# A change to a kernel

A Trainium2 kernel in raw Bass. Each change is traced through the code before it is run; then its result is given, and at the end why.

## The inputs

From the reference program:

~~~python
D_MODEL = 2048
BATCH = 1
SEQ = 256
DEPTH = 2
HEAD_DIM = 128
N_HEADS = D_MODEL // HEAD_DIM
MIX_WIDTH = N_HEADS * HEAD_DIM
N_SB_HEADS = N_HEADS // 2
N_FOX_HEADS = N_HEADS - N_SB_HEADS
SB_WIDTH = N_SB_HEADS * HEAD_DIM
FOX_WIDTH = N_FOX_HEADS * HEAD_DIM
P_IN = 3 * SB_WIDTH + 4 * FOX_WIDTH + N_FOX_HEADS
D_FF = (11 * D_MODEL) // 4
N_EXPERTS = 8
TOP_K = 2
D_FF_EXPERT = D_MODEL // 2
BLOCK_Q = 128
N_QUERY_CHUNKS = 8
NORM_EPS = 1e-6
kernel_name = "hybrid_stickbreak_fox_moe_trunk"
_drawn_inputs = setup_inputs
def setup_inputs(seed: int = 0) -> dict:
    key = jax.random.key(seed)
    ks = jax.random.split(key, 20)
    n_dense = (DEPTH + 1) // 2
    n_moe = DEPTH // 2
    nrm = jax.random.normal
    f32 = jnp.float32
    def gain(k, shape):
        return 1.0 + 0.02 * nrm(k, shape, f32)
    return {
        "x": nrm(ks[0], (BATCH, SEQ, D_MODEL), f32),
        "attn_norm": gain(ks[1], (DEPTH, D_MODEL)),
        "w_in": nrm(ks[2], (DEPTH, D_MODEL, P_IN), f32) * D_MODEL ** -0.5,
        "b_forget": 0.1 * nrm(ks[3], (DEPTH, N_FOX_HEADS), f32),
        "fox_q_norm": gain(ks[4], (DEPTH, HEAD_DIM)),
        "fox_k_norm": gain(ks[5], (DEPTH, HEAD_DIM)),
        "sb_out_norm": gain(ks[6], (DEPTH, SB_WIDTH)),
        "fox_out_norm": gain(ks[7], (DEPTH, FOX_WIDTH)),
        "w_out": nrm(ks[8], (DEPTH, MIX_WIDTH, D_MODEL), f32) * MIX_WIDTH ** -0.5,
        "ffn_norm": gain(ks[9], (DEPTH, D_MODEL)),
        "dense_w_gate": nrm(ks[10], (n_dense, D_MODEL, D_FF), f32) * D_MODEL ** -0.5,
        "dense_w_up": nrm(ks[11], (n_dense, D_MODEL, D_FF), f32) * D_MODEL ** -0.5,
        "dense_w_down": nrm(ks[12], (n_dense, D_FF, D_MODEL), f32) * D_FF ** -0.5,
        "router_w": nrm(ks[13], (n_moe, D_MODEL, N_EXPERTS), f32) * D_MODEL ** -0.5,
        "moe_w_gate": nrm(ks[14], (n_moe, N_EXPERTS, D_MODEL, D_FF_EXPERT), f32) * D_MODEL ** -0.5,
        "moe_w_up": nrm(ks[15], (n_moe, N_EXPERTS, D_MODEL, D_FF_EXPERT), f32) * D_MODEL ** -0.5,
        "moe_w_down": nrm(ks[16], (n_moe, N_EXPERTS, D_FF_EXPERT, D_MODEL), f32) * D_FF_EXPERT ** -0.5,
        "final_norm": gain(ks[17], (D_MODEL,)),
    }
def setup_inputs(seed=0):
    import zlib
    import numpy as np
    out = dict(_drawn_inputs(seed))
    spreads = {}
    factors = {'fox_q_norm': 7.249, 'fox_k_norm': 4.584, 'fox_out_norm': 2.913, 'final_norm': 2.826}
    for name, (base, spread) in spreads.items():
        noise = np.random.default_rng([zlib.crc32(name.encode()), seed]).standard_normal(out[name].shape)
        drawn = base * np.exp(spread * noise) if base else spread * noise
        out[name] = __import__('jax').numpy.asarray(drawn.astype(out[name].dtype))
    for name, factor in factors.items():
        out[name] = (out[name] * factor).astype(out[name].dtype)
    return out
~~~

## The kernel

This version passes the check below. Parts that the changes do not touch are left out, as marked.

~~~python
from contextlib import ExitStack
import concourse.bass as bass
from concourse import mybir
F32 = mybir.dt.float32
F32R = mybir.dt.float32r
U32 = mybir.dt.uint32
ALU = mybir.AluOpType
ACT = mybir.ActivationFunctionType
AX = mybir.AxisListType
P = 128
COLS = 512
BLOCKS = 2
UNIT_CHUNKS = 2
# ... lines 14 to 16 left out
POOL_UNIT = 3
LEAD = 3
# ... lines 19 to 22 left out
class Own:
    def __init__(self):
# ... lines 25 to 30 stand in the diff
    def leave(self, trips):
        assert self.n - self.start == self.per, (self.n, self.start, self.per)
        self.n, self.i = self.start + self.per * trips, None
def lin(const, per=0, i=None):
    return const if i is None else i * per + const
def trunk(nc, x, attn_norm, w_in, b_forget, fox_q_norm, fox_k_norm, sb_out_norm, fox_out_norm, w_out,
          ffn_norm, dense_w_gate, dense_w_up, dense_w_down, router_w, moe_w_gate, moe_w_up, moe_w_down,
          final_norm, out):
    D = x.shape[2]
    DEPTH = w_in.shape[0]
    CH = D // P
    HEADS = sb_out_norm.shape[1] // P
    W = sb_out_norm.shape[1]
    EXPERTS = router_w.shape[2]
    F_EXP = moe_w_gate.shape[3]
# ... lines 46 to 48 left out
    GC = COLS // P
    JOB_UNITS = CH // UNIT_CHUNKS
    jobs = []
# ... lines 52 to 55 left out
    NJ = len(jobs)
    PROJ_UNITS = NJ * JOB_UNITS
    out_units = []
    for c in (0, 2):
# ... lines 60 to 65 stand in the diff
    for q in range(4):
        steps.setdefault(quad_start[q], []).append(("qk", q, 0))
# ... lines 68 to 71 left out
    GROUPS = [dense_w_gate.shape[2] // COLS, EXPERTS * F_EXP // COLS]
    UP_UNITS, DOWN_UNITS = JOB_UNITS, GC // UNIT_CHUNKS
# ... lines 74 to 77 left out
    HALVES = F_EXP // COLS
    M0 = ffn_start[1]
    DOWN0 = 2 * HALVES * UP_UNITS
# ... lines 81 to 84 left out
    down_end = {DOWN0 + n: c for n, (c, k) in enumerate(down_units) if k == HALVES * DOWN_UNITS - 1}
    put_at = {u + 2 if c < NCOL - 1 else u: c for u, c in down_end.items()}
    pick_at = {DOWN0 + 3: 0, DOWN0 + 6: 1, DOWN0 + 9: 2, PASS_UNITS - 1: 3}
# ... lines 88 to 101 stand in the diff
            return ctx.enter_context(nc.sbuf_tensor(name, shape, dt))
        def sem(name):
            return ctx.enter_context(nc.semaphore(name))
# ... lines 105 to 108 left out
        a_hi = sb("a_hi", [P, CH, BLOCKS * P], F32R)
        a_lo = sb("a_lo", [P, CH, BLOCKS * P], F32R)
# ... lines 111 to 120 left out
        q_nat, k_nat, v_nat, g_nat = (nat[:, n] for n in range(4))
        silu, hid = nat[:, 1], nat[:, 2]
        silu1, hid1 = nat[:, 2, 0], nat[:, 3, 0]
        eg = sb("eg", [P, BLOCKS, COLS])
# ... lines 125 to 127 left out
        ident = sb("ident", [P, P])
        ones = sb("ones", [P, P])
        tri_ge = sb("tri_ge", [P, P])
        tri_le = sb("tri_le", [P, P])
# ... lines 132 to 134 left out
        thin_hi = sb("thin_hi", [P, 3, CH, HEADS], F32R)
        thin_lo = sb("thin_lo", [P, 3, CH, HEADS], F32R)
        thin = eg[:, 0, 0:3 * P].rearrange("p (t c n) -> p t c n", t=3, c=CH)
        rows = eg[:, 1, 0:P]
        NG_ATT, NG_FFN, NG_HEAD, NG_QK = 0, 2 * CH, 4 * CH, 4 * CH + 4 * HEADS
# ... lines 140 to 152 stand in the diff
        rl = sm[:, 128:132]
        lg, gts, eq = (sm[:, 136 + 16 * n:152 + 16 * n].rearrange("p (b n) -> p b n", b=2) for n in range(3))
# ... lines 155 to 179 left out
        ncT = sb("ncT", [HEADS, BLOCKS * P])
        acc = ctx.enter_context(nc.psum_tensor("acc", [P, 2, BLOCKS, COLS], F32))
        X = ctx.enter_context(nc.psum_tensor("X", [P, 4, COLS], F32))
        loaded = [sem(f"loaded{s}") for s in range(RAW_SLOTS)]
        hi_ready = sem("hi_ready")
        lo_ready = sem("lo_ready")
# ... lines 186 to 198 stand in the diff
        r_ready = sem("r_ready")
        xn_ready = sem("xn_ready")
        xnT_ps = sem("xnT_ps")
        a_hi_ready = sem("a_hi_ready")
        a_ready = sem("a_ready")
        f_ps = sem("f_ps")
        f_x = sem("f_x")
        f_ln = sem("f_ln")
        f_log = sem("f_log")
        c_ps = sem("c_ps")
        c_ready = sem("c_ready")
        g_exp = sem("g_exp")
# ... lines 211 to 232 left out
        o_normed = sem("o_normed")
        oT_ps = sem("oT_ps")
# ... lines 235 to 240 stand in the diff
        ranks_ps = sem("ranks_ps")
        table_ready = sem("table_ready")
# ... lines 243 to 258 left out
        hT_hi = sem("hT_hi")
        hT_ready = sem("hT_ready")
# ... lines 261 to 273 stand in the diff
                slot = tile % RAW_SLOTS
                if i is not None or tile >= RAW_SLOTS:
# ... lines 276 to 278 left out
                              src.rearrange("(c p) n -> p c n", p=P)).then_inc(loaded[slot], 16)
            def load_wide(tile, w, col, per=0, i=None):
# ... lines 281 to 287 stand in the diff
                    load_wide(tile + j * CH // GC, w_in[layer], slice(col, col + COLS))
                for n, (c, u) in enumerate(out_units):
# ... lines 290 to 345 left out
        def _(pool):
# ... lines 347 to 357 left out
            pool.affine_select(out=tri_le[:], in_=ones[:], compare_op=ALU.is_ge, fill=0.0, base=0,
                               pattern=[[1, P]], channel_multiplier=-1).then_inc(consts, 1)
            for at in (0, 2 * P):
                pool.affine_select(out=sb_off[:, at:at + P], in_=sb_off[:, at:at + P], compare_op=ALU.is_gt,
                                   fill=-1.0, base=0, pattern=[[1, P]], channel_multiplier=-1).then_inc(consts, 1)
                pool.affine_select(out=fx_neg[:, at:at + P], in_=fx_neg[:, at:at + P], compare_op=ALU.is_ge,
                                   fill=NEG, base=0, pattern=[[-1, P]], channel_multiplier=1).then_inc(consts, 1)
            pool.affine_select(out=onehot[:], in_=onehot[:], compare_op=ALU.not_equal, fill=1.0, base=0,
                               pattern=[[-1, HEADS], [0, P]], channel_multiplier=1).then_inc(consts, 1)
            def low_parts(u, per, i):
                pool.wait_ge(hi_ready, lin(u + 1, per, i))
                low_ready(pool, u - 1, per, i)
                nc.gpsimd.tensor_tensor(w_lo[:, u % SPLIT_SLOTS],
                                        raw[:, (u // TILE_UNITS) % RAW_SLOTS, u % TILE_UNITS],
                                        w_hi[:, u % SPLIT_SLOTS].bitcast(F32), ALU.subtract).then_inc(pool_ready, 1)
# ... lines 373 to 378 stand in the diff
            for q in range(4):
                pool.wait_ge(n_hi_ready, q + 1)
                nc.gpsimd.tensor_tensor(n_lo[:, :, q * COLS:(q + 1) * COLS], nat[:, 2 + q % 2],
                                        n_hi[:, :, q * COLS:(q + 1) * COLS].bitcast(F32), ALU.subtract)\
                  .then_inc(n_lo_ready, 1)
# ... lines 384 to 391 stand in the diff
            own = Own()
            def split_hi(u, per=0, i=None):
                slot = u % SPLIT_SLOTS
                tile = u // TILE_UNITS
                if u % TILE_UNITS == 0:
                    act.wait_ge(loaded[tile % RAW_SLOTS],
                                lin(16 * (tile // RAW_SLOTS + 1), 16 * per // (TILE_UNITS * RAW_SLOTS), i))
                if i is not None or u >= SPLIT_SLOTS:
                    act.wait_ge(used, lin(u - SPLIT_SLOTS + 1, per, i))
                nc.scalar.activation(w_hi[:, slot], raw[:, tile % RAW_SLOTS, u % TILE_UNITS], ACT.Copy)\
                  .then_inc(hi_ready, 1)
            def rsqrt_guess(y, s, n, scale, signal):
                nc.scalar.activation(y, s, ACT.Ln, bias=epsc[:, 0:1], scale=scale).then_inc(act_own, 1)
                act.wait_ge(act_own, own.up())
# ... lines 406 to 411 stand in the diff
                rsqrt_guess(rr, ss, 2, 1.0 / D, ss_ready)
            def input_hi(n, quarter):
                act.wait_ge(xnT_ps, 4 * n + quarter + 1)
# ... lines 415 to 420 left out
            for l in range(DEPTH):
                for src, at, n in ((attn_norm, NG_ATT + l * CH, CH), (ffn_norm, NG_FFN + l * CH, CH),
                                   (sb_out_norm, NG_HEAD + 2 * l * HEADS, HEADS),
                                   (fox_out_norm, NG_HEAD + (2 * l + 1) * HEADS, HEADS)):
                    act.dma_start(rows[at:at + n, :], src[l].rearrange("(c p) -> c p", p=P)).then_inc(small_in, 16)
# ... lines 426 to 442 stand in the diff
                if layer:
                    act.wait_ge(free[0], att_uses[layer])
# ... lines 445 to 450 stand in the diff
                for u in range(ATT_UNITS):
                    split_hi(U0 + u + LEAD)
# ... lines 453 to 459 stand in the diff
                        nc.scalar.activation(fl, fl, ACT.Exp, scale=-1.0).then_inc(act_own, 1)
                        act.wait_ge(act_own, own.up())
                        nc.scalar.activation(fl, fl, ACT.Ln, bias=1.0).then_inc(f_ln, 1)
                    if j < NJ and last:
# ... lines 464 to 466 left out
                        if what == "q":
                            act.wait_ge(used, U0 + u + 1)
                            if quad == 3:
                                act.wait_ge(free[(j - 1) % 2], att_uses[layer] + (j - 1) // 2 + 1)
                            if quad < 2:
                                nc.scalar.activation(q_nat, pair, ACT.Copy).then_inc(free[j % 2], 1)
                            else:
                                nc.scalar.activation(q_nat, pair, ACT.Copy).then_inc(q_done, 1)
# ... lines 475 to 531 left out
                act.wait_ge(free[0], ffn_uses[layer])
                act.wait_ge(free[1], ffn_uses[layer])
                norm_guess(2 * L + 1)
                for quarter in range(2 if L == 0 else 4):
                    input_hi(2 * L + 1, quarter)
                if L == 1:
# ... lines 538 to 545 stand in the diff
                                         X[:, 0:2].rearrange("p a n -> p (a n)"), ACT.Copy).then_inc(hT_hi, 1)
                for u in range(UP_UNITS):
# ... lines 548 to 580 left out
            with act.Fori(0, passes) as i:
                for u in range(PASS_UNITS):
# ... lines 583 to 593 left out
                    if u in down_end:
                        c = down_end[u]
                        act.wait_ge(used, lin(M0 + u + 1, PASS_UNITS, i))
                        if c >= 2:
                            act.wait_ge(y_ps, lin(c - 1, NCOL, i))
                        nc.scalar.activation(y_h[:, c % 2], acc[:, 0, c % 2], ACT.Copy).then_inc(y_hi_ready, 1)
# ... lines 600 to 606 left out
            rsqrt_guess(rr, ss, 2, 1.0 / D, ss_ready)
        @block.vector
# ... lines 609 to 615 stand in the diff
                nc.vector.tensor_tensor(w_lo[:, slot], raw[:, (u // TILE_UNITS) % RAW_SLOTS, u % TILE_UNITS],
                                        w_hi[:, slot].bitcast(F32), ALU.subtract).then_inc(lo_ready, 1)
            def refine(y, s, x_, t_, scale, guessed, value):
                nc.vector.tensor_scalar(x_, s, scale, EPS, ALU.mult, ALU.add).then_inc(dve_own, 1)
                own.up()
                dve.wait_ge(guessed, value)
                nc.vector.tensor_tensor(t_, y, y, ALU.mult).then_inc(dve_own, 1)
                dve.wait_ge(dve_own, own.up())
                nc.vector.tensor_tensor(t_, t_, x_, ALU.mult).then_inc(dve_own, 1)
                dve.wait_ge(dve_own, own.up())
                nc.vector.tensor_scalar(t_, t_, -0.5, 1.5, ALU.mult, ALU.add).then_inc(dve_own, 1)
                dve.wait_ge(dve_own, own.up())
                nc.vector.tensor_tensor(y, y, t_, ALU.mult).then_inc(dve_own, 1)
                dve.wait_ge(dve_own, own.up())
            def input_lo(n, quarter):
                for k in range(4 * quarter, 4 * quarter + 4):
# ... lines 632 to 634 left out
                    nc.vector.scalar_tensor_tensor(
                        out=a_lo[:, k, :], in0=X[:, bank, (k % 2) * 256:(k % 2) * 256 + 256],
                        scalar=gain[:, g:g + 1], in1=a_hi[:, k, :].bitcast(F32), op0=ALU.mult,
                        op1=ALU.subtract).then_inc(a_ready, 1)
            def norm(n):
                dve.wait_ge(ss_ready, n + 1)
                refine(rr, ss, xx, tt, 1.0 / D, ss_ready, n + 1)
                def rows_quarter(quarter):
                    if quarter >= 2:
                        dve.wait_ge(xnT_ps, 4 * n + quarter - 1)
                    for b in range(BLOCKS):
                        ins = nc.vector.tensor_scalar(xn[:, quarter % 2, b], h[:, b, quarter * COLS:(quarter + 1) * COLS],
                                                      rr[:, b:b + 1], None, ALU.mult)
                    ins.then_inc(xn_ready, 1)
# ... lines 649 to 654 stand in the diff
                    nc.vector.tensor_scalar(gq[:], gain[:, NG_QK:NG_QK + 2], SCALE, None, ALU.mult)
                for quarter in range(2):
                    input_lo(n, quarter)
                    rows_quarter(quarter + 2)
            def wide(ap, n):
                return ap.rearrange("p (n o) -> p n o", o=1).broadcast_to([P, n, P])
            def add_to_h(c, s, end):
# ... lines 662 to 672 stand in the diff
                norm(2 * L)
                for u in range(ATT_UNITS):
                    split_lo(U0 + u + LEAD)
# ... lines 676 to 693 stand in the diff
                        pair = acc[:, j % 2]
                        use = att_uses[layer] + j // 2 + 1
                        if what == "k":
                            dve.wait_ge(used, U0 + u + 1)
                            if quad < 2:
                                nc.vector.tensor_copy(k_nat, pair).then_inc(free[j % 2], 1)
                            else:
                                nc.vector.tensor_copy(k_nat, pair).then_inc(k_done, 1)
                        if quad >= 2 and what in "qk":
                            dve.wait_ge(free[j % 2], use)
                            nc.vector.reduce_sum(kss, eg[:].rearrange("p b (h n) -> p (b h) n", n=P), AX.X)\
# ... lines 705 to 713 stand in the diff
                        dve.wait_ge(sq_sum, n + 1)
                        refine(kr, kss, hx, ht, 1.0 / P, sq_r, n + 1)
                        v = (q_nat if what == "q" else k_nat).rearrange("p b (h n) -> p (b h) n", n=P)
                        nc.vector.tensor_tensor(v, v, wide(kr, 8), ALU.mult).then_inc(q_done if what == "q" else k_done, 1)
# ... lines 718 to 804 left out
                if L == 1:
                    input_lo(3, 2)
                    input_lo(3, 3)
# ... lines 808 to 823 stand in the diff
                    nc.vector.tensor_tensor(o_lo[:, 0:GC].rearrange("p c n -> p (c n)"),
                                            X[:, 0:2].rearrange("p a n -> p (a n)"),
                                            o_hi[:, 0:GC].rearrange("p c n -> p (c n)").bitcast(F32),
                                            ALU.subtract).then_inc(hT_ready, 1)
                for u in range(UP_UNITS):
# ... lines 829 to 835 stand in the diff
                        split_lo(F1 + u + LEAD, GROUP_UNITS, i)
                        if u == UP_UNITS - 1:
# ... lines 838 to 845 stand in the diff
                    own.leave(NG - 1)
# ... lines 847 to 856 left out
            for q in range(4):
                if q >= 2:
                    dve.wait_ge(n_lo_ready, q - 1)
                for b in range(BLOCKS):
                    ins = nc.vector.scalar_tensor_tensor(out=nat[:, 2 + q % 2, b],
                                                         in0=h[:, b, q * COLS:(q + 1) * COLS], scalar=rr[:, b:b + 1],
                                                         in1=gain_row[:, q * COLS:(q + 1) * COLS], op0=ALU.mult,
# ... lines 864 to 870 stand in the diff
                own.up()
# ... lines 872 to 951 left out
            with dve.Fori(0, passes) as i:
                own.enter(i, OWN_DVE_PASS)
                for u in range(PASS_UNITS):
                    split_lo(M0 + u + LEAD, PASS_UNITS, i)
# ... lines 956 to 967 stand in the diff
                        dve.wait_ge(used, lin(M0 + u + 1, PASS_UNITS, i))
                        dve.wait_ge(free[0], lin(ffn_uses[1] + half + 1, 4, i))
                        dve.wait_ge(slot_ready, i + 1)
                        nc.vector.scalar_tensor_tensor(out=hid1, in0=acc[:, 0, 1], scalar=slot_gate, in1=silu1,
                                                       op0=ALU.mult, op1=ALU.mult).then_inc(free[1], 1)
                    if u in turn_at:
                        dve.wait_ge(hT_hi, lin(GROUPS[0] + turn_at[u] + 1, HALVES, i))
                        at = slice(turn_at[u] * GC, turn_at[u] * GC + GC)
                        nc.vector.tensor_tensor(hT_l[:, at].rearrange("p c n -> p (c n)"), X[:, 0],
                                                hT_h[:, at].rearrange("p c n -> p (c n)").bitcast(F32),
                                                ALU.subtract).then_inc(hT_ready, 1)
# ... lines 979 to 1000 left out
        def _(pe):
            def products(lhs_hi, lhs_lo, k0, s, first, last, u, per=0, i=None):
                slot = u % SPLIT_SLOTS
                low_ready(pe, u, per, i)
                for c in range(UNIT_CHUNKS):
                    for b in range(BLOCKS):
                        hi = lhs_hi[:, k0 + c, b * P:(b + 1) * P]
                        lo = lhs_lo[:, k0 + c, b * P:(b + 1) * P]
                        dst = acc[:, s, b]
# ... lines 1010 to 1014 left out
            def turn_input(n, quarter):
                pe.wait_ge(xn_ready, 4 * n + quarter + 1)
                if quarter >= 2:
                    pe.wait_ge(a_ready, CH * n + 4 * (quarter - 1))
                for k in range(4):
                    for b in range(BLOCKS):
                        bank = 2 * (quarter % 2) + k // 2
# ... lines 1022 to 1038 stand in the diff
                U0 = layer_start[layer]
                turn_input(2 * L, 0)
# ... lines 1041 to 1043 left out
                for u in range(ATT_UNITS):
                    if u < PROJ_UNITS:
                        j, ju = u // JOB_UNITS, u % JOB_UNITS
                        s, use = j % 2, att_uses[layer] + j // 2
                        if ju == 0 and use > 0:
                            pe.wait_ge(free[s], use)
                        if j == 0:
                            if ju in (2, 4):
                                turn_input(2 * L, ju // 2 + 1)
                            pe.wait_ge(a_ready, CH * 2 * L + UNIT_CHUNKS * (ju + 1))
                        first, last, lhs, k0 = ju == 0, ju == JOB_UNITS - 1, (a_hi, a_lo), UNIT_CHUNKS * ju
                    else:
                        c, ju = out_units[u - PROJ_UNITS]
                        s, use = c % 2, att_uses[layer] + NJ // 2 + c // 2
                        if ju == 0:
                            pe.wait_ge(free[s], use)
                        if c == 0:
                            pe.wait_ge(oT_ready, 8 * L + ju + 1)
# ... lines 1062 to 1078 stand in the diff
                        if name == "qk":
                            if fx:
                                pe.wait_ge(q_done, 4 * L + 2 * (q - 2) + 2)
                                pe.wait_ge(k_done, 4 * L + 2 * (q - 2) + 2)
                            else:
                                jq = 3 * q
                                pe.wait_ge(free[jq % 2], att_uses[layer] + jq // 2 + 1)
                                pe.wait_ge(free[(jq + 1) % 2], att_uses[layer] + (jq + 1) // 2 + 1)
# ... lines 1087 to 1132 left out
                        elif name == "values":
# ... lines 1134 to 1136 left out
                            for a in range(2):
                                v = v_nat[:, :, (2 * p + a) * P:(2 * p + a + 1) * P]
                                lo, hi_ = a * P, (2 + a) * P
# ... lines 1140 to 1149 left out
                F0, G0, A0, NG = ffn_start[layer], groups_before[layer], ffn_uses[layer], GROUPS[layer]
# ... lines 1151 to 1186 left out
                with pe.Fori(0, NG - 1) as i:
# ... lines 1188 to 1192 left out
                    down_jobs(0, True, F1 + 2 * UP_UNITS, 1, i)
                F2 = F1 + GROUP_UNITS * (NG - 1)
# ... lines 1195 to 1204 stand in the diff
            nc.tensor.matmul(X[:, 0, EXPERTS:2 * EXPERTS], tri_le[:], both_e[:, 1], start=False, stop=True)
            nc.tensor.matmul(X[:, 0, 2 * EXPERTS:3 * EXPERTS], ones[:], both_e[:, 0], start=True, stop=False)
# ... lines 1207 to 1221 left out
            def pass_products(lhs_hi, lhs_lo, k0, s, first, last, u, i):
                slot = u % SPLIT_SLOTS
                low_ready(pe, M0 + u, PASS_UNITS, i)
                for c in range(UNIT_CHUNKS):
                    hi, lo, dst = lhs_hi[:, k0 + c], lhs_lo[:, k0 + c], acc[:, 0, s]
# ... lines 1227 to 1301 left out
~~~

## The check

Each version is built for the chip and then run in the instruction-level simulator with its race detector on. The run must end, and the outputs must be finite and agree with the reference within bounds. A version can fail by a data race, a semaphore race, a deadlock, NaN or inf, wrong values, a read of memory that it has not written, or a refusal by the build. The simulator fills memory that was never written with NaN and refuses most reads of bytes that still belong to an earlier tile.

## Change 1, to the kernel above

~~~diff
--- before.py
+++ after.py
@@ -25,6 +25,8 @@
         self.n, self.i, self.per = 0, None, 0
     def up(self):
         self.n += 1
+        return self.n if self.i is None else self.i * self.per + self.n
+    def now(self):
         return self.n if self.i is None else self.i * self.per + self.n
     def enter(self, i, per):
         self.i, self.per, self.start = i, per, self.n
@@ -60,6 +62,7 @@
         for cc, us in ((c, range(6)), (c + 1, range(6)), (c, (6, 7)), (c + 1, (6, 7))):
             out_units += [(cc, u) for u in us]
     ATT_UNITS = PROJ_UNITS + len(out_units)
+    F_AT = 2 * JOB_UNITS
     quad_start = [(1 + max(j for j in range(NJ) if jobs[j][0] == q)) * JOB_UNITS for q in range(4)]
     PAIR_STEPS = (("scores", 0, 0), ("second", 3, 2), ("values", 5, 3), ("turn", 8, 5))
     steps = {}
@@ -88,14 +91,16 @@
     turn_at = {2 * UP_UNITS + 1: 0, DOWN0 + 1: 1}
     MAX_PASSES = EXPERTS + (2 * BLOCKS * P - EXPERTS) // P
     TABLE = 16
-    OWN_DVE_PASS = 7
+    OWN_DVE_PASS = 9
     assert MAX_PASSES < TABLE and M0 % 8 == 0 and PASS_UNITS % 8 == 0
     groups_before = [0, GROUPS[0]]
     ATT_USES = (NJ + NCOL) // 2
     att_uses = [0, ATT_USES + 3 * GROUPS[0]]
     ffn_uses = [u + ATT_USES for u in att_uses]
     LATE_QUARTERS = {1: 2, 3: 3}
-    OWN_DVE_GROUP = 2
+    SILU_STEPS = 2 + BLOCKS
+    OWN_DVE_GROUP = SILU_STEPS
+    silu_at = {2 * UP_UNITS - 1: 0, 2 * UP_UNITS: 1, 2 * UP_UNITS + 2: 2, 2 * UP_UNITS + 4: 3}
     gexp = [0, 2 + GROUPS[0]]
     with ExitStack() as ctx:
         def sb(name, shape, dt=F32):
@@ -140,13 +145,14 @@
         NROWS = NG_QK + 4
         gain = sb("gain", [P, P])
         gq = sb("gq", [P, 2])
-        bf = sb("bf", [P, 2, HEADS])
+        bf = sb("bf", [HEADS, DEPTH])
         epsc = sb("epsc", [P, 1])
         sm = sb("sm", [P, 192])
         ss, rr, xx, tt = (sm[:, 2 * n:2 * n + 2] for n in range(4))
         hss, hr, hx, ht = (sm[:, 8 + 8 * n:16 + 8 * n] for n in range(4))
         kss, kr = (sm[:, 40 + 8 * n:48 + 8 * n] for n in range(2))
-        fz, fl, logf = (sm[:, 56 + 16 * n:72 + 16 * n].rearrange("p (b n) -> p b n", b=2) for n in range(3))
+        fz, fl, fm, fc = (eg[0:HEADS, n // 2, n % 2 * BLOCKS * P:(n % 2 + 1) * BLOCKS * P] for n in range(4))
+        rt_logits = eg[0:EXPERTS, 0, 0:BLOCKS * P]
         cum = sm[:, 104:120].rearrange("p (b n) -> p b n", b=2)
         nm = sm[:, 120:124]
         lsum = sm[:, 124:128]
@@ -186,13 +192,14 @@
         pool_ready = sem("pool_ready")
         used = sem("used")
         free = [sem(f"free{s}") for s in range(2)]
-        x_in = sem("x_in")
+        x_in = [sem(f"x_in{b}") for b in range(BLOCKS)]
         small_in = sem("small_in")
         fin_in = sem("fin_in")
         stored = sem("stored")
         consts = sem("consts")
         gain_ps = sem("gain_ps")
         gain_ready = sem("gain_ready")
+        thin_in = sem("thin_in")
         thin_h = sem("thin_h")
         thin_ready = sem("thin_ready")
         ss_ready = sem("ss_ready")
@@ -235,6 +242,8 @@
         oT_hi = sem("oT_hi")
         oT_ready = sem("oT_ready")
         rt_ps = sem("rt_ps")
+        rt_copied = sem("rt_copied")
+        rtT_ps = sem("rtT_ps")
         rt_max = sem("rt_max")
         rt_exp = sem("rt_exp")
         chosen = sem("chosen")
@@ -261,13 +270,20 @@
         act_own = sem("act_own")
         dve_own = sem("dve_own")
         pool_own = sem("pool_own")
+        def pools(u):
+            return u % 2 == 1 if u >= M0 else u % 4 == POOL_UNIT
         def low_ready(eng, u, per=0, i=None):
-            if u % 4 == POOL_UNIT:
+            if u >= M0:
+                if pools(u):
+                    eng.wait_ge(pool_ready, lin(M0 // 4 + (u - M0) // 2 + 1, per // 2, i))
+                else:
+                    eng.wait_ge(lo_ready, lin(3 * M0 // 4 + (u - M0) // 2 + 1, per // 2, i))
+            elif pools(u):
                 eng.wait_ge(pool_ready, lin(u // 4 + 1, per // 4, i))
             else:
                 eng.wait_ge(lo_ready, lin(3 * (u // 4) + u % 4 + 1, 3 * per // 4, i))
         block = ctx.enter_context(nc.Block())
-        N_SMALL = 13
+        N_SMALL = 5 * DEPTH + 2
         @block.sync
         def _(sp_):
             def load(tile, src, per=0, i=None):
@@ -281,7 +297,7 @@
                 for t in range(CH // GC):
                     load(tile + t, w[t * COLS:(t + 1) * COLS, col], per, i)
             for b in range(BLOCKS):
-                sp_.dma_start(h[:, b, :], x[0, b * P:(b + 1) * P, :]).then_inc(x_in, 16)
+                sp_.dma_start(h[:, b, :], x[0, b * P:(b + 1) * P, :]).then_inc(x_in[b], 16)
             for layer in range(DEPTH):
                 tile = layer_start[layer] // TILE_UNITS
                 for j, (_, _, col) in enumerate(jobs):
@@ -373,6 +389,7 @@
             with pool.Fori(0, M0 // 8) as i:
                 low_parts(POOL_UNIT, 8, i)
                 low_parts(4 + POOL_UNIT, 8, i)
+            low_parts(M0 + 1, 0, None)
             pool.wait_ge(w_ready, 8 * DEPTH)
             nc.gpsimd.iota(count, pattern=[[1, P]], base=0, channel_multiplier=0,
                            allow_small_or_imprecise_dtypes=True).then_inc(pool_own, 1)
@@ -384,8 +401,8 @@
             pool.wait_ge(table_ready, 1)
             passes = pool.value_load(table[0:1, TABLE:TABLE + 1], min_val=EXPERTS, max_val=MAX_PASSES)
             with pool.Fori(0, passes * (PASS_UNITS // 8)) as i:
-                low_parts(M0 + POOL_UNIT, 8, i)
-                low_parts(M0 + 4 + POOL_UNIT, 8, i)
+                for n in range(3, 11, 2):
+                    low_parts(M0 + n, 8, i)
         N_CONSTS = 8
         @block.scalar
         def _(act):
@@ -406,6 +423,8 @@
                 nc.scalar.activation(y, y, ACT.Exp, scale=-0.5).then_inc(signal, 1)
             def norm_guess(n):
                 for b in range(BLOCKS):
+                    if n == 0:
+                        act.wait_ge(x_in[b], 16)
                     nc.scalar.activation(scr[:, 0:D], h[:, b, :], ACT.Square, accum_out=ss[:, b:b + 1])\
                       .then_inc(act_own, 1)
                     act.wait_ge(act_own, own.up())
@@ -426,17 +445,8 @@
             act.dma_start(rows[NG_QK:NG_QK + 2, :], fox_q_norm[:, :]).then_inc(small_in, 16)
             act.dma_start(rows[NG_QK + 2:NG_QK + 4, :], fox_k_norm[:, :]).then_inc(small_in, 16)
             for l in range(DEPTH):
-                act.dma_start(thin[:, l], w_in[l].rearrange("(c p) n -> p c n", p=P)[:, :, 3 * W + 4 * W:])\
-                   .then_inc(small_in, 16)
-            act.dma_start(thin[:, 2], router_w[0].rearrange("(c p) n -> p c n", p=P)).then_inc(small_in, 16)
-            act.dma_start(bf[:], b_forget.rearrange("(a l) n -> a l n", a=1).broadcast_to([P, DEPTH, HEADS]))\
-               .then_inc(small_in, 16)
+                act.dma_start(bf[:, l:l + 1], b_forget[l].rearrange("(n o) -> n o", o=1)).then_inc(small_in, 16)
             act.wait_ge(consts, 1)
-            act.wait_ge(small_in, 16 * (4 * DEPTH + 6))
-            nc.scalar.activation(thin_hi[:], thin, ACT.Copy).then_inc(thin_h, 1)
-            for u in range(LEAD):
-                split_hi(u)
-            act.wait_ge(x_in, 16 * BLOCKS)
             for layer in range(DEPTH):
                 L = layer
                 U0 = layer_start[layer]
@@ -445,6 +455,12 @@
                     act.wait_ge(free[1], att_uses[layer])
                 norm_guess(2 * L)
                 if layer == 0:
+                    for l in range(DEPTH):
+                        act.dma_start(thin[:, l], w_in[l].rearrange("(c p) n -> p c n", p=P)[:, :, 3 * W + 4 * W:])\
+                           .then_inc(thin_in, 16)
+                    act.dma_start(thin[:, 2], router_w[0].rearrange("(c p) n -> p c n", p=P)).then_inc(thin_in, 16)
+                    for u in range(LEAD):
+                        split_hi(u)
                     act.wait_ge(gain_ready, 1)
                 for quarter in range(2):
                     input_hi(2 * L, quarter)
@@ -453,7 +469,10 @@
                     if u in LATE_QUARTERS:
                         input_hi(2 * L, LATE_QUARTERS[u])
                     j, last = u // JOB_UNITS, u % JOB_UNITS == JOB_UNITS - 1
-                    if u == JOB_UNITS:
+                    if layer == 0 and u == JOB_UNITS - 3:
+                        act.wait_ge(thin_in, 16 * (DEPTH + 1))
+                        nc.scalar.activation(thin_hi[:], thin, ACT.Copy).then_inc(thin_h, 1)
+                    if u == F_AT + 1:
                         act.wait_ge(f_x, L + 1)
                         nc.scalar.activation(fl, fz, ACT.Abs).then_inc(act_own, 1)
                         act.wait_ge(act_own, own.up())
@@ -538,8 +557,11 @@
                     break
                 F0, G0, A0, NG = ffn_start[layer], groups_before[layer], ffn_uses[layer], GROUPS[layer]
                 def gate_exp(end, i=None):
+                    if i is not None:
+                        act.wait_ge(free[1], lin(A0 + 1, 3, i))
                     act.wait_ge(used, lin(end, GROUP_UNITS, i))
                     nc.scalar.activation(eg[:], acc[:, 0], ACT.Exp, scale=-1.0).then_inc(g_exp, 1)
+                    nc.scalar.activation(silu, acc[:, 0], ACT.Copy).then_inc(free[0], 1)
                 def hidden_hi(n, per=0, i=None):
                     act.wait_ge(hT_ps, lin(G0 + n + 1, per, i))
                     nc.scalar.activation(o_hi[:, 0:GC].rearrange("p c n -> p (c n)"),
@@ -609,7 +631,7 @@
         def _(dve):
             own = Own()
             def split_lo(u, per=0, i=None):
-                if u % 4 == POOL_UNIT:
+                if pools(u):
                     return
                 slot = u % SPLIT_SLOTS
                 dve.wait_ge(hi_ready, lin(u + 1, per, i))
@@ -649,6 +671,9 @@
                 rows_quarter(0)
                 rows_quarter(1)
                 if n == 0:
+                    for u in range(LEAD):
+                        split_lo(u)
+                    dve.wait_ge(consts, N_CONSTS)
                     dve.wait_ge(gain_ps, 1)
                     nc.vector.tensor_copy(gain[:, 0:NROWS], X[:, 3, 0:NROWS]).then_inc(gain_ready, 1)
                     dve.wait_ge(gain_ready, 1)
@@ -662,11 +687,6 @@
                 dve.wait_ge(used, end)
                 nc.vector.tensor_tensor(h[:, :, c * COLS:(c + 1) * COLS], h[:, :, c * COLS:(c + 1) * COLS],
                                         acc[:, s], ALU.add).then_inc(free[s], 1)
-            dve.wait_ge(thin_h, 1)
-            nc.vector.tensor_tensor(thin_lo[:], thin, thin_hi[:].bitcast(F32), ALU.subtract).then_inc(thin_ready, 1)
-            for u in range(LEAD):
-                split_lo(u)
-            dve.wait_ge(consts, N_CONSTS)
             for layer in range(DEPTH):
                 L = layer
                 U0 = layer_start[layer]
@@ -676,18 +696,24 @@
                     if u in LATE_QUARTERS:
                         input_lo(2 * L, LATE_QUARTERS[u])
                     j, last = u // JOB_UNITS, u % JOB_UNITS == JOB_UNITS - 1
-                    if u == JOB_UNITS:
+                    if layer == 0 and u == JOB_UNITS - 2:
+                        dve.wait_ge(thin_h, 1)
+                        nc.vector.tensor_tensor(thin_lo[:], thin, thin_hi[:].bitcast(F32), ALU.subtract)\
+                          .then_inc(thin_ready, 1)
+                    if u == F_AT:
+                        dve.wait_ge(small_in, 16 * N_SMALL)
                         dve.wait_ge(f_ps, L + 1)
-                        for b in range(BLOCKS):
-                            ins = nc.vector.tensor_tensor(fz[:, b], X[:, 0, b * HEADS:(b + 1) * HEADS], bf[:, L], ALU.add)
-                        ins.then_inc(f_x, 1)
+                        nc.vector.tensor_scalar(fz, X[0:HEADS, 0, 0:BLOCKS * P], bf[:, L:L + 1], None, ALU.add)
+                        nc.vector.tensor_scalar(fm, X[0:HEADS, 0, 0:BLOCKS * P], bf[:, L:L + 1], 0.0, ALU.add, ALU.min)\
+                          .then_inc(f_x, 1)
+                    if u == F_AT + 2:
                         dve.wait_ge(f_ln, L + 1)
-                        nc.vector.scalar_tensor_tensor(out=logf, in0=fz, scalar=0.0, in1=fl, op0=ALU.min,
-                                                       op1=ALU.subtract).then_inc(f_log, 1)
-                    if u == JOB_UNITS + 2:
+                        nc.vector.tensor_tensor_scan(fc, fm, fl, 0.0, ALU.add, ALU.subtract).then_inc(f_log, 1)
+                        dve.wait_ge(f_log, L + 1)
+                        nc.vector.tensor_scalar(ncT[:], fc, -1.0, None, ALU.mult)
+                    if u == F_AT + 5:
                         dve.wait_ge(c_ps, L + 1)
-                        nc.vector.tensor_copy(cum, X[:, 1, 0:2 * HEADS].rearrange("p (b n) -> p b n", b=2))
-                        nc.vector.tensor_scalar(ncT[:], X[0:HEADS, 2, 0:BLOCKS * P], -1.0, None, ALU.mult)\
+                        nc.vector.tensor_copy(cum, X[:, 1, 0:2 * HEADS].rearrange("p (b n) -> p b n", b=2))\
                           .then_inc(c_ready, 1)
                     if j < NJ and last:
                         quad, what, _ = jobs[j]
@@ -705,9 +731,12 @@
                               .then_inc(sq_sum, 1)
                         if what == "g":
                             dve.wait_ge(g_exp, gexp[L] + quad - 1)
-                            nc.vector.tensor_scalar(g_nat, eg[:], 1.0, None, ALU.add).then_inc(dve_own, 1)
-                            dve.wait_ge(dve_own, own.up())
-                            nc.vector.reciprocal(g_nat, g_nat).then_inc(free[j % 2], 1)
+                            nc.vector.tensor_scalar(g_nat, eg[:], 1.0, None, ALU.add).then_inc(free[j % 2], 1)
+                    if 0 < j <= NJ and u % JOB_UNITS < BLOCKS and jobs[j - 1][1] == "g":
+                        dve.wait_ge(free[(j - 1) % 2], att_uses[layer] + (j - 1) // 2 + 1)
+                        gb = g_nat[:, u % JOB_UNITS]
+                        nc.vector.reciprocal(gb, gb).then_inc(dve_own, 1)
+                        own.up()
                     if 0 < j <= NJ and u % JOB_UNITS == 0 and jobs[j - 1][0] >= 2 and jobs[j - 1][1] in "qk":
                         what = jobs[j - 1][1]
                         n = 4 * L + (jobs[j - 1][0] - 2) * 2 + "qk".index(what)
@@ -808,16 +837,21 @@
                     break
                 F0, G0, A0, NG = ffn_start[layer], groups_before[layer], ffn_uses[layer], GROUPS[layer]
                 F1 = F0 + UP_UNITS
-                def gate_silu(n, per=0, i=None):
-                    dve.wait_ge(g_exp, lin(gexp[L] + 2 + n + 1, per, i))
-                    nc.vector.tensor_scalar(eg[:], eg[:], 1.0, None, ALU.add).then_inc(dve_own, 1)
-                    dve.wait_ge(dve_own, own.up())
-                    nc.vector.reciprocal(eg[:], eg[:]).then_inc(dve_own, 1)
-                    dve.wait_ge(dve_own, own.up())
-                    nc.vector.tensor_tensor(silu, acc[:, 0], eg[:], ALU.mult).then_inc(free[0], 1)
+                def gate_silu(step, n, per=0, i=None):
+                    if step == 0:
+                        dve.wait_ge(g_exp, lin(gexp[L] + 2 + n + 1, per, i))
+                        nc.vector.tensor_scalar(eg[:], eg[:], 1.0, None, ALU.add).then_inc(dve_own, 1)
+                    elif step <= BLOCKS:
+                        dve.wait_ge(dve_own, own.now())
+                        nc.vector.reciprocal(eg[:, step - 1], eg[:, step - 1]).then_inc(dve_own, 1)
+                    else:
+                        dve.wait_ge(free[0], lin(A0 + 3 * n + 1, 3 * per, i))
+                        dve.wait_ge(dve_own, own.now())
+                        nc.vector.tensor_tensor(silu, silu, eg[:], ALU.mult).then_inc(dve_own, 1)
+                    own.up()
                 def hidden(n, per=0, i=None):
                     dve.wait_ge(used, lin(F1 + GROUP_UNITS * n + UP_UNITS, GROUP_UNITS * per, i))
-                    dve.wait_ge(free[0], lin(A0 + 3 * n + 1, 3 * per, i))
+                    dve.wait_ge(dve_own, own.now())
                     nc.vector.tensor_tensor(hid, acc[:, 1], silu, ALU.mult).then_inc(free[1], 1)
                 def hidden_lo(n, per=0, i=None):
                     dve.wait_ge(hT_hi, lin(G0 + n + 1, per, i))
@@ -829,7 +863,8 @@
                     split_lo(F0 + u + LEAD)
                     if u in LATE_QUARTERS:
                         input_lo(2 * L + 1, LATE_QUARTERS[u])
-                gate_silu(0)
+                for step in range(SILU_STEPS):
+                    gate_silu(step, 0)
                 with dve.Fori(0, NG - 1) as i:
                     own.enter(i, OWN_DVE_GROUP)
                     for u in range(GROUP_UNITS):
@@ -838,8 +873,8 @@
                             hidden(0, 1, i)
                         if u == TURN_AT:
                             hidden_lo(0, 1, i)
-                        if u == 2 * UP_UNITS - 1:
-                            gate_silu(1, 1, i)
+                        if u in silu_at:
+                            gate_silu(silu_at[u], 1, 1, i)
                         if u >= 2 * UP_UNITS and u % DOWN_UNITS == DOWN_UNITS - 1:
                             c = (u - 2 * UP_UNITS) // DOWN_UNITS
                             add_to_h(c, 1 - c % 2, lin(F1 + u + 1, GROUP_UNITS, i))
@@ -864,7 +899,9 @@
                                                          op1=ALU.mult)
                 ins.then_inc(n_ready, 1)
             dve.wait_ge(rt_ps, 1)
-            nc.vector.tensor_copy(gts, X[:, 2, 0:16].rearrange("p (b n) -> p b n", b=2)).then_inc(dve_own, 1)
+            nc.vector.tensor_copy(rt_logits, acc[0:EXPERTS, 0, 0, 0:BLOCKS * P]).then_inc(rt_copied, 1)
+            dve.wait_ge(rtT_ps, 1)
+            nc.vector.tensor_copy(gts, acc[:, 0, 1, 0:16].rearrange("p (b n) -> p b n", b=2)).then_inc(dve_own, 1)
             dve.wait_ge(dve_own, own.up())
             for b in range(BLOCKS):
                 nc.vector.max(top[:, b], gts[:, b]).then_inc(dve_own, 1)
@@ -956,12 +993,18 @@
                     if u == 3:
                         dve.wait_ge(put_ready, i + 1)
                         nc.vector.tensor_copy(slot_gate, X[:, 1, BLOCKS * P:BLOCKS * P + 1]).then_inc(slot_ready, 1)
-                    if u < DOWN0 and u % (2 * UP_UNITS) == UP_UNITS - 1:
-                        dve.wait_ge(g_exp, lin(gexp[1] + 2 + u // (2 * UP_UNITS) + 1, HALVES, i))
+                    half, step = u // (2 * UP_UNITS), u % (2 * UP_UNITS) - (UP_UNITS - 1)
+                    if u < DOWN0 and step == 0:
+                        dve.wait_ge(g_exp, lin(gexp[1] + 2 + half + 1, HALVES, i))
                         nc.vector.tensor_scalar(eg[:, 0], eg[:, 0], 1.0, None, ALU.add).then_inc(dve_own, 1)
-                        dve.wait_ge(dve_own, own.up())
-                        nc.vector.reciprocal(eg[:, 0], eg[:, 0]).then_inc(dve_own, 1)
-                        dve.wait_ge(dve_own, own.up())
+                        own.up()
+                    if u < DOWN0 and step in (1, 3):
+                        part = eg[:, 0, step // 2 * (COLS // 2):(step // 2 + 1) * (COLS // 2)]
+                        dve.wait_ge(dve_own, own.now())
+                        nc.vector.reciprocal(part, part).then_inc(dve_own, 1)
+                        own.up()
+                    if u < DOWN0 and step == 5:
+                        dve.wait_ge(dve_own, own.now())
                         nc.vector.tensor_tensor(silu1, acc[:, 0, 0], eg[:, 0], ALU.mult).then_inc(free[0], 1)
                     if u < DOWN0 and u % (2 * UP_UNITS) == 2 * UP_UNITS - 1:
                         half = u // (2 * UP_UNITS)
@@ -1022,17 +1065,14 @@
                         at = (k % 2) * 256 + b * P
                         ins = nc.tensor.transpose(X[:, bank, at:at + P], xn[:, quarter % 2, b, k * P:(k + 1) * P], ident[:])
                 ins.then_inc(xnT_ps, 1)
-            def thin_products(n, dst, signal):
-                for b in range(BLOCKS):
-                    for k in range(CH):
-                        hi, lo = a_hi[:, k, b * P:(b + 1) * P], a_lo[:, k, b * P:(b + 1) * P]
-                        d = dst[:, b * HEADS:(b + 1) * HEADS]
-                        nc.tensor.matmul(d, hi, thin_hi[:, n, k], start=k == 0, stop=False)
-                        nc.tensor.matmul(d, hi, thin_lo[:, n, k], start=False, stop=False)
-                        ins = nc.tensor.matmul(d, lo, thin_hi[:, n, k], start=False, stop=k == CH - 1)
-                ins.then_inc(signal, 1)
+            def thin_products(n, dst, chunks):
+                for k in chunks:
+                    for w, a in ((thin_hi, a_hi), (thin_lo, a_hi), (thin_hi, a_lo)):
+                        ins = nc.tensor.matmul(dst, w[:, n, k], a[:, k], start=k == 0 and w is thin_hi and a is a_hi,
+                                               stop=k == CH - 1 and a is a_lo)
+                return ins
             pe.wait_ge(consts, N_CONSTS)
-            pe.wait_ge(thin_ready, 1)
+            pe.wait_ge(small_in, 16 * N_SMALL)
             nc.tensor.transpose(X[:, 3, 0:NROWS], rows[0:NROWS, :], ident[0:NROWS, 0:NROWS]).then_inc(gain_ps, 1)
             for layer in range(DEPTH):
                 L = layer
@@ -1062,17 +1102,19 @@
                         first, last, lhs, k0 = ju == 0, ju == JOB_UNITS - 1, (o_hi, o_lo), UNIT_CHUNKS * ju
                     ins = products(*lhs, k0, s, first, last, U0 + u)
                     ins.then_inc(used, 1)
-                    if u == JOB_UNITS - 1:
-                        thin_products(L, X[:, 0], f_ps)
-                    if u == JOB_UNITS + 1:
+                    if JOB_UNITS <= u < F_AT:
+                        if u == JOB_UNITS:
+                            pe.wait_ge(thin_ready, 1)
+                        k = UNIT_CHUNKS * (u - JOB_UNITS)
+                        ins = thin_products(L, X[0:HEADS, 0, 0:BLOCKS * P], range(k, k + UNIT_CHUNKS))
+                        if u == F_AT - 1:
+                            ins.then_inc(f_ps, 1)
+                    if u == F_AT + 4:
                         pe.wait_ge(f_log, L + 1)
-                        nc.tensor.matmul(X[:, 1, 0:HEADS], tri_le[:], logf[:, 0], start=True, stop=True)
-                        nc.tensor.matmul(X[:, 1, HEADS:2 * HEADS], ones[:], logf[:, 0], start=True, stop=False)
-                        nc.tensor.matmul(X[:, 1, HEADS:2 * HEADS], tri_le[:], logf[:, 1], start=False, stop=True)
-                        nc.tensor.matmul(X[0:HEADS, 2, 0:P], logf[:, 0], tri_le[:], start=True, stop=True)
-                        nc.tensor.matmul(X[0:HEADS, 2, P:2 * P], logf[:, 0], ones[:], start=True, stop=False)
-                        nc.tensor.matmul(X[0:HEADS, 2, P:2 * P], logf[:, 1], tri_le[:], start=False, stop=True)\
-                          .then_inc(c_ps, 1)
+                        for b in range(BLOCKS):
+                            ins = nc.tensor.transpose(X[:, 1, b * HEADS:(b + 1) * HEADS], fc[:, b * P:(b + 1) * P],
+                                                      ident[0:HEADS, 0:HEADS])
+                        ins.then_inc(c_ps, 1)
                     for name, q, p in steps.get(u, ()):
                         nq, np_ = 4 * L + q, 8 * L + 2 * q + p
                         fx = q >= 2
@@ -1195,10 +1237,18 @@
                 input_job(1, A0 + 3 * (NG - 1), F2)
                 turn_hidden(NG - 1)
                 down_jobs(NG - 1, False, F2 + UP_UNITS)
-            turn_input(3, 2)
-            turn_input(3, 3)
-            pe.wait_ge(a_ready, CH * 4)
-            thin_products(2, X[:, 2], rt_ps)
+            logits = acc[0:EXPERTS, 0, 0, 0:BLOCKS * P]
+            for quarter in range(4):
+                if quarter < 2:
+                    turn_input(3, quarter + 2)
+                pe.wait_ge(a_ready, CH * 3 + 4 * (quarter + 1))
+                ins = thin_products(2, logits, range(4 * quarter, 4 * quarter + 4))
+            ins.then_inc(rt_ps, 1)
+            pe.wait_ge(rt_copied, 1)
+            for b in range(BLOCKS):
+                ins = nc.tensor.transpose(acc[:, 0, 1, b * EXPERTS:(b + 1) * EXPERTS], rt_logits[:, b * P:(b + 1) * P],
+                                          ident[0:EXPERTS, 0:EXPERTS])
+            ins.then_inc(rtT_ps, 1)
             pe.wait_ge(chosen, 1)
             nc.tensor.matmul(X[:, 0, 0:EXPERTS], tri_le[:], both_e[:, 0], start=True, stop=True)
             nc.tensor.matmul(X[:, 0, EXPERTS:2 * EXPERTS], ones[:], both_e[:, 0], start=True, stop=False)
~~~

### Trace

**Step 1. Hunks in order.**
- `Own.now()` reads the counter without raising it.
- `F_AT = 2 * JOB_UNITS`. `OWN_DVE_PASS` is 9, `SILU_STEPS` is 4, and `silu_at` is new.
- `bf` becomes `[HEADS, DEPTH]`. `fz, fl, fm, fc, rt_logits` become views of `eg`.
- `x_in` is split per block. `thin_in`, `rt_copied` and `rtT_ps` are new semaphores.
- `pools`/`low_ready` alternate DVE and Pool from `M0` on. `N_SMALL` becomes 12.
- Pool: `low_parts(M0 + 1)`, then odd units 3 to 9 in the pass loop.
- ACT: per-block waits in `norm_guess`; thin loads and lead splits move; `gate_exp` also copies `acc[:, 0]` to `silu` and raises `free[0]`.
- DVE: moved lead splits and thin low part, forget gate by scan, split reciprocals, `gate_silu` in four steps, router copy, pass SiLU in pieces.
- PE: transposed thin products in `X[0:8, 0, 0:256]`, `fc` transposes into `X[:, 1]`, router logits in `acc[:, 0]`.

**Step 2. Small loads.** Does 16 * 12 match? The loop issues 4 row loads for each of 2 layers, which is 8. The two q/k norm lines give 10, and two `bf` columns give 12. The PE's `pe.wait_ge(small_in, 16 * N_SMALL)` waits for the full sum, so every load has landed. `thin_in` collects 3 loads, and ACT waits for 48.

**Step 3. Start order.** Could moving the lead splits form a cycle? ACT runs `norm_guess(0)`, then the thin DMAs, then `split_hi(0..2)`. DVE's `norm` waits `ss_ready` from that same `norm_guess`, then writes two row quarters, then splits. PE needs only constants and small loads for `gain_ps`. ACT's later `gain_ready` wait is met by DVE after its splits. No cycle is found here.

**Step 4. Views of `eg`.** `thin` covers columns 0:384 of half 0, and `fl` covers 256:512 of it. ACT reads `thin` at u = 5. DVE reads it at u = 6 after `thin_h` and writes `fz` at u = 16. ACT writes `fl` at u = 17, after `f_x`, which follows `thin_ready` through the PE's `f_ps`. `rows` is read by the PE transpose, and DVE waits `gain_ps` before `fm` is written. The overlaps are ordered.

**Step 5. Forget gate.** The product of `w[:, n, k]` [128, 8] and `a[:, k]` [128, 256] is [8, 256]. `start` is set only on the first hi·hi product and `stop` on the last lo product, over u = 8..15 in one bank. Layer-start turns of X end at u = 4, and `quad_start[0]` is 24 if job 2 closes quad 0, as `jq = 3 * q` indicates. The scan computes `fm + state - fl`, the running log-sigmoid. `f_log` is waited before `ncT` and by the PE before its transposes.

**Step 6. `X[:, 1]` after the new timing.** DVE copies `cum` at u = 21, whereas it formerly did so at u = 10, before the `k` release at u = 15. Does the `qk` step at u = 24 wait for that copy? Its printed waits name only the q and k releases. `low_ready(24)` follows `split_lo(24)`, which precedes the copy in the same iteration. The banks that `qk` writes and any further wait stand in left-out lines, so a race here is possible but unproven.

**Step 7. Split counts from `M0`.** Even unit `M0 + 2m` is low count `3*M0/4 + m + 1`; odd unit `M0 + 2m + 1` is Pool count `M0/4 + m + 1`. `low_parts(M0 + 1)` supplies m = 0, and the loop's n = 3, 5, 7, 9 supply m = 1..4, four per trip, matching `per // 2` for 8. The wait for raw-slot reuse in `load` is left out, so its agreement with the new counts is not shown.

**Step 8. `gate_silu`, first group.** After attention `free[0]` stands at A0, since ATT_USES = (14 + 4) / 2 = 9 releases per slot. Group 0's gate copy in `gate_exp` makes it A0 + 1. The call `gate_silu(3, 0)` waits `A0 + 3*0 + 1` and passes. Step counts on `dve_own` are 1 + 2 + 1 = 4, equal to `OWN_DVE_GROUP`.

**Step 9. `gate_silu` in the loop, trip i = 0.** UP_UNITS is 8, DOWN_UNITS is 2 and there are four column jobs, so a group has 24 units. `silu_at` is {15: 0, 16: 1, 18: 2, 20: 3}. What does step 3 wait for? `dve.wait_ge(free[0], lin(A0 + 3 * n + 1, 3 * per, i))` with n = 1, per = 1, i = 0 is A0 + 4.

Which increments exist by u = 20? DVE releases by `add_to_h(c, 1 - c % 2, ...)`: c = 0 at u = 17 on slot 1, c = 1 at u = 19 on slot 0, c = 2 at u = 21 on slot 1, c = 3 at u = 23 on slot 0. So `free[0]` holds gate 0, gate 1 and c = 1: A0 + 3.

**Step 10. Can another engine supply the fourth?** Each group raises `free[0]` three times, as `att_uses` (`ATT_USES + 3 * GROUPS[0]`) confirms: one gate and columns 1 and 3. Gate 2's ACT copy would be another, but its `gate_exp` with i = 1 waits `free[1]` >= A0 + 4. Slot 1 counts hidden 0, c = 0 and c = 2 as A0 + 3, so A0 + 4 needs `hidden` of the next trip. That `hidden` and c = 3 both stand later in DVE's own stream. The bass wait blocks that stream, so DVE waits for its own later instruction.

The old code used the same constant in `hidden`, reached in the next trip after c = 3 had raised the count to A0 + 4. Moving the wait to u = 20 left the value ahead of its increment. The dense layer has 5632 / 512 = 11 groups, so trip 0 runs on every input.

**Step 11. Remaining places.** In the loop, `gate_exp` waits `free[1]` A0 + 1 + 3i, the `hidden` release, so `silu` is not overwritten early. Per pass, two halves each add one `dve_own` increment, so 7 becomes 9. Router logits in `acc[:, 0]` follow `a_ready` of norm 3, later than the last output add. `rt_copied` orders the transposes, and `gts` is read after `rtT_ps`.

**Step 12. Weighing.** The DVE self-wait in layer 0's feed-forward loop holds on every schedule. The possible `X[:, 1]` conflict of step 6 would come earlier but rests on lines not printed. The forecast is a hang: DVE stops at u = 20 of the first trip, then ACT and PE starve.

Verdict before the run: it deadlocks (chance of passing: 4 in 100).

### Result

The version deadlocked.

~~~text
DeadlockException: Deadlock detected!
simulate(): machine quiescent with 7 timeline(s) still parked — deadlock:
  Core 0: ACT waits for PE, PE waits for ACT.
  The program has branches, so an instruction said to be still to come may never run.
  Core 0: ACT is stuck at I-1486 (Activation, kernel.py:418): used (Sem107) is 176 and must be >= 177. PE I-7012 (Matmult, kernel.py:1055) adds 1 on each pass of its loop, and PE is stuck in that loop at I-10783; 231 more instructions would add to it.
  Core 0: PE is stuck at I-10783 (FusedRegOps, just before kernel.py:1053): free1 (Sem109) is 11 and must be >= 12. ACT I-1779 (Activation, kernel.py:491) would add 1, but comes 160 instructions after I-1486, where ACT is stuck; 18 more instructions would add to it.
  Core 0: SP is stuck at I-10728 (FusedRegOps, just before kernel.py:294): lo_ready (Sem105) is 132 and must be >= 134. DVE I-3329 (TensorTensor, kernel.py:638) adds 1 on each pass of its loop, and DVE is stuck in that loop at I-3423; 160 more instructions would add to it.
  Core 0: PL is stuck at I-745 (TensorTensor, kernel.py:386): lo_ready (Sem105) is 132 and must be >= 135. DVE I-3329 (TensorTensor, kernel.py:638) adds 1 on each pass of its loop, and DVE is stuck in that loop at I-3423; 160 more instructions would add to it.
  Core 0: DVE is stuck at I-3423 (RegisterAlu, just before kernel.py:850): free0 (Sem108) is 12 and must be >= 13. ACT I-1567 (Activation, kernel.py:564) adds 1 on each pass of its loop, and ACT is stuck in that loop at I-1486; 17 more instructions would add to it.
~~~

## Trying a fix

Step 9 found it. DVE's own line has free0 at 12, needing 13: A0 + 4 with A0 = 9. Gate i + 1's copy makes the count A0 + 2 + 3i, so `gate_silu` must wait for that; group 0 keeps A0 + 1.

~~~diff
--- before.py
+++ after.py
@@ -846,5 +846,5 @@
                         nc.vector.reciprocal(eg[:, step - 1], eg[:, step - 1]).then_inc(dve_own, 1)
                     else:
-                        dve.wait_ge(free[0], lin(A0 + 3 * n + 1, 3 * per, i))
+                        dve.wait_ge(free[0], lin(A0 + n + 1, 3 * per, i))
                         dve.wait_ge(dve_own, own.now())
                         nc.vector.tensor_tensor(silu, silu, eg[:], ALU.mult).then_inc(dve_own, 1)
~~~

The calls use n = 0 outside the loop and n = 1 inside it, giving A0 + 1 and A0 + 2 + 3i, the counts after each ACT copy. Column 1's release follows that copy through the PE's slot wait, so it cannot stand in for it. The sums of `free` stay the same. The main risk is a hidden second fault: the later `cum` copy beside the `qk` writes of step 6, or the expert passes, which have not run yet. Chance of passing: 77 in 100.

The patched version passed the check.

The patched version passed in the simulator, though it was not run on a chip. The patch cures the fault: the four-step split, the ACT copy and the other hunks stay, and nothing is given up. The forecast states "the PE's slot wait" as a fact, but for the down jobs that wait stands in left-out lines, so it is only likely. The pass does not prove any other hunk alone, and the printed code shows no other place to mend.

## Why change 1 failed

A wait for at least a count is met only by increments that do not depend on the waiting engine's later instructions. Before the change `hidden` held this wait one trip later, after column 3's release. The lower count is safe because column 1's release is likely ordered after the gate copy.

A chip would hang too: the Trainium skill's page on debugging hangs lists unsatisfiable semaphore waits as a cause.

The trace in hindsight. Steps 9 and 10 decided it: the count at u = 20 holds, and so does the point that gate 2's copy depends on later DVE releases. The run parked before that copy's wait. PE needs `free1` at 12, which is A0 + 3. By step 10's count that is column 2's release, which stands behind DVE's wait, and ACT in turn waits for PE's `used`.

The result bears out step 8's A0 = 9. Step 6's doubt about `X[:, 1]` rested on left-out lines; those timing lines stay in the patched version, which drew no race report in the simulator. Step 7's doubt about the raw-slot reuse wait rested on left-out lines as well, and the patched version again met no complaint. That pass settles neither point for the chip.

To carry over. When a semaphore wait is moved earlier in an engine's stream, recount at the new place which increments have been issued by then; a value that was safe one trip later may need an increment that the same engine issues further on.
